# A change to a kernel

A Trainium2 kernel in raw Bass. Each change is traced through the code before it is run; then its result is given, and at the end why.

## The inputs

From the reference program:

~~~python
D_MODEL = 1024
BATCH = 1
SEQ = 512
DEPTH = 1
D_CONV = D_MODEL
CONV_A_WIDTH = 31
D_RNN = 1536
N_RNN_HEADS = 16
RNN_HEAD_DIM = D_RNN // N_RNN_HEADS
CONV_B_WIDTH = 4
LRU_C = 8.0
D_FF = 4 * D_MODEL
EPS = 1e-6
SPLITS = (D_CONV, D_CONV, D_RNN, D_RNN, D_MODEL, D_MODEL)
D_IN = sum(SPLITS)
DEPTH_2 = 2
N_A_LAYERS = DEPTH_2 // 2
N_B_LAYERS = DEPTH_2 - N_A_LAYERS
HGRN_EXPAND = 128
HGRN_HEADS = D_MODEL // HGRN_EXPAND
HGRN_DK = HGRN_EXPAND
HGRN_DV = D_MODEL // HGRN_HEADS
HGRN_CHUNK = 64
MLA_HEADS = 16
MLA_NOPE = 128
MLA_ROPE = 64
MLA_V = 128
MLA_Q_LORA = 256
MLA_KV_LORA = 256
ROPE_THETA = 10000.0
QBLOCK = 128
D_FF_2 = 4 * D_MODEL
_drawn_inputs = setup_inputs
def setup_inputs(seed=0):
    out = dict(first_inputs(seed))
    for name, value in second_inputs(seed + 1).items():
        if name != "x":
            out[name + "_2"] = value
    return out
def setup_inputs(seed=0):
    import zlib
    import numpy as np
    out = dict(_drawn_inputs(seed))
    spreads = {}
    factors = {'g_mix': 4.281,
     'conv_a_b': 2.858,
     'ln_g': 5.279,
     'ln_b': 6.024,
     'b_rg_a': 8.0,
     'b_rg_x': 8.0,
     'g_mlp': 2.754,
     'hgrn_norm_2': 3.411,
     'hgrn_g_norm_2': 4.615,
     'mla_norm_2': 8.0,
     'mla_q_norm_2': 8.0,
     'kv_in_norm_2': 8.0,
     'kv_norm_2': 8.0,
     'final_norm_2': 8.806,
     'mlp_norm_2': 3.877}
    for name, (base, spread) in spreads.items():
        noise = np.random.default_rng([zlib.crc32(name.encode()), seed]).standard_normal(out[name].shape)
        drawn = base * np.exp(spread * noise) if base else spread * noise
        out[name] = __import__('jax').numpy.asarray(drawn.astype(out[name].dtype))
    for name, factor in factors.items():
        out[name] = (out[name] * factor).astype(out[name].dtype)
    return out
~~~

## The kernel

This version passes the check below. Parts that the changes do not touch are left out, as marked.

~~~python
from contextlib import ExitStack
import numpy as np
import concourse.bass as bass
from concourse import mybir
P = 128
T = 512
TB = T // P
D = 1024
KD = D // P
D_RNN = 1536
RT = D_RNN // P
TAPS_A = 31
# ... lines 13 to 15 left out
NOPE, ROPE = 128, 64
# ... lines 17 to 19 left out
SCALE = float(NOPE + ROPE) ** -0.5
# ... lines 21 to 58 left out
FIRST = {}
_at = 0
for _name, _n in CHUNKS:
    FIRST[_name] = _at
# ... lines 63 to 68 left out
def build_program(nc, a, out):
    ctx = ExitStack()
    with ctx:
        top = [nc.sbuf_base + (-nc.sbuf_base) % 32]
        def place(name, shape, dt, at=None):
            size = int(np.prod(shape[1:])) * (1 if dt == U8 else 4)
            where = top[0] if at is None else at
            if at is None:
                top[0] += size + (-size) % 32
            return nc.alloc_sbuf_tensor_at(name, list(shape), dt, offset=where), where
        def sem(name):
            return ctx.enter_context(nc.semaphore(name))
        raw, _ = place("raw", [P, 2, 2048], F32)
        w_hi, _ = place("w_hi", [P, 2, 2048], F32R)
        w_lo, _ = place("w_lo", [P, 2, 2048], F32R)
        vec, _ = place("vec", [P, N_COLUMNS], F32)
        ident, _ = place("ident", [P, P], F32)
        ones, _ = place("ones", [P, P], F32)
        small, _ = place("small", [P, 128], F32)
        tmp, a_tmp = place("tmp", [P, 4, T], F32)
        rst, a_rst = place("rst", [P, 2, T], F32)
        X, _ = place("X", [P, KD, T], F32)
        XH, a_xh = place("XH", [P, KD, T], F32R)
        XL, _ = place("XL", [P, KD, T], F32R)
        S = top[0]
        TILE = T * 4
        x_tm, _ = place("x_tm", [P, TB, D], F32, S)
        CO, _ = place("CO", [P, KD, T], F32, S)
        MH, _ = place("MH", [P, KD, T], F32R, S)
        V, _ = place("V", [P, RT, T], F32, S + 8 * TILE)
        VGH, _ = place("VGH", [P, RT, T], F32R, S + 8 * TILE)
        G, _ = place("G", [P, RT, T], F32, S + 20 * TILE)
        VGL, _ = place("VGL", [P, RT, T], F32R, S + 20 * TILE)
        XBR_MORE = RT * 4 * 4
        XBR, _ = place("XBR", [P, RT, 4 + T], F32, S + 20 * TILE)
        SBG, _ = place("SBG", [P, KD, T], F32, S + 32 * TILE + XBR_MORE)
        ML, _ = place("ML", [P, KD, T], F32R, S + 32 * TILE + XBR_MORE)
        XHU, _ = place("XHU", [P, KD, T], F32R, S + 8 * TILE)
        XLU, _ = place("XLU", [P, KD, T], F32R, S + 32 * TILE + XBR_MORE)
        GA, _ = place("GA", [P, KD, T], F32, S + 40 * TILE + XBR_MORE)
        M, _ = place("M", [P, KD, T], F32, S + 40 * TILE + XBR_MORE)
        PAD = TAPS_A - 1
        UP, _ = place("UP", [P, 2, PAD + T], F32, a_tmp)
        VH, _ = place("VH", [P, 3, T], F32R, S + 32 * TILE + XBR_MORE)
        VL, _ = place("VL", [P, 3, T], F32R, S + 35 * TILE + XBR_MORE)
# ... lines 114 to 117 left out
        at_end = S + 48 * TILE + XBR_MORE
        FH, _ = place("FH", [P, KD, T], F32R, S)
        FL, _ = place("FL", [P, KD, T], F32R, S + KD * TILE)
        base = S
        OH, _ = place("OH", [P, KD, T], F32R, base)
        OL, _ = place("OL", [P, KD, T], F32R, base + 8 * TILE)
# ... lines 124 to 133 left out
        at_h, made = base + 16 * TILE, []
# ... lines 135 to 139 left out
        AH, _ = place("AH", [P, HEADS_M, T], F32R, a_xh)
        AL, _ = place("AL", [P, HEADS_M, T], F32R, S)
        base = S + 16 * TILE
        KN, _ = place("KN", [P, 4, T], F32, base)
        QN, _ = place("QN", [P, 4, T], F32, base + 4 * TILE)
        VT, _ = place("VT", [P, TB, 512], F32, base + 8 * TILE)
# ... lines 146 to 154 stand in the diff
        neg_t, _ = place("neg_t", [P, P], F32, base + 27 * TILE + 512)
        CKH, _ = place("CKH", [P, 2, T], F32R, base + 28 * TILE)
        CKL, _ = place("CKL", [P, 2, T], F32R, base + 30 * TILE)
        CQH, _ = place("CQH", [P, 2, T], F32R, a_tmp)
        CQL, _ = place("CQL", [P, 2, T], F32R, a_tmp + 2 * TILE)
        CQ, _ = place("CQ", [P, 8, T], F32, S + 8 * TILE)
        CK, _ = place("CK", [P, 8, T], F32, S)
        XH2, _ = place("XH2", [P, KD, T], F32R, base)
        XL2, _ = place("XL2", [P, KD, T], F32R, base + 8 * TILE)
        y_tm, _ = place("y_tm", [P, TB, D], F32, S)
        assert max(at_end, at_h, base + 32 * TILE) <= nc.sbuf_usable_end, (
            max(at_end, at_h, base + 32 * TILE) - nc.sbuf_usable_end)
        ps = ctx.enter_context(nc.psum_tensor("ps", [P, 8, T], F32))
# ... lines 168 to 171 left out
        parts_in = sem("parts_in")
        consts_in = sem("consts_in")
        x_in = [sem(f"x_in_{n}") for n in range(4)]
        ident_in = sem("ident_in")
        out_done = sem("out_done")
        S_ = {}
        def s_(name):
            if name not in S_:
                S_[name] = sem(name)
            return S_[name]
        taken_over = {
# ... lines 183 to 190 stand in the diff
            return s_(taken_over[name][0]), value + taken_over[name][1]
        kinds = {
            "norm": ["n_mix"],
            "scaled": ["n_mlp0", "n_hg", "n_mlp1", "n_mla", "n_kv", "n_mlp2"],
            "small": ["cq", "ckv"],
            "mlp": ["mlp0", "mlp1", "mlp2"],
            "sum": ["wo", "hwo", "mwo"],
        }
        kind_of = {n: kind for kind, stages in kinds.items() for n in stages}
        def signals(n, what):
            if kind_of[n] == "norm":
                return {"sq": TB, "mean": 1, "ln": 1, "inv": 1}.get(what, KD)
            if kind_of[n] == "scaled":
                if what in ("hi", "lo"):
                    return KD
                return 0 if n in ("n_hg", "n_mla") else {"sq": KD, "add": KD - 1, "mean": 1, "ln": 1, "inv": 1}[what]
# ... lines 207 to 218 left out
        def dcol(name, k):
            return vec[:, bass.ds(k + COLUMN[name], 1)]
# ... lines 221 to 230 left out
        class Count:
            def __init__(self, eng, name):
                self.eng, self.sem, self.at = eng, s_(name), 0
            def put(self, instruction):
                instruction.then_inc(self.sem, 1)
                self.at = self.at + 1
                return self.at
            def wait(self, value=None):
                self.eng.wait_ge(self.sem, self.at if value is None else value)
        def inverse_act(act, n, width, dst=None):
            act.activation(rst[:, 0], ps[:, 7], ACT.Ln, bias=col("eps"), scale=1.0 / width).then_inc(sig(n, "ln"), 1)
# ... lines 242 to 244 left out
        def norm_dve(dve, n, gain, between):
            for k in range(KD + 1):
# ... lines 247 to 253 left out
                if k >= 1:
                    dve.wait_ge(*at(n, "hi", k))
                    dve.tensor_tensor(XL[:, k - 1], tmp[:, 2 + (k - 1) % 2], XH[:, k - 1].bitcast(F32),
                                      ALU.subtract).then_inc(sig(n, "lo"), 1)
        def scaled_act(act, n, k, ready, gain, off=0, xh=XH):
            act.wait_ge(*ready)
            act.activation(xh[:, k], X[:, k], ACT.Copy, scale=col(gain, off + k)).then_inc(sig(n, "hi"), 1)
        def square_act(act, n, k):
            if k >= 4:
                act.wait_ge(*at(n, "add", k - 4 + (k == 4)))
# ... lines 264 to 268 left out
        def scaled_dve(dve, n, k, gain, off=0, xh=XH, xl=XL):
            dve.wait_ge(*at(n, "hi", k + 1))
            dve.scalar_tensor_tensor(xl[:, k], X[:, k], col(gain, off + k), xh[:, k].bitcast(F32), ALU.mult,
                                     ALU.subtract).then_inc(sig(n, "lo"), 1)
        def square_dve(dve, n, k):
# ... lines 274 to 276 left out
            if k >= 2:
                dve.wait_ge(*at(n, "add", k - 1))
            dve.tensor_tensor(rst[:, 0], rst[:, 0] if k >= 2 else tmp[:, 0], tmp[:, k % 4], ALU.add)\
                .then_inc(sig(n, "add"), 1)
        def squares_pe(pe, n):
            pe.wait_ge(*at(n, "add", KD - 1))
            pe.matmul(ps[:, 7], ones[:], rst[:, 0], start=True, stop=True).then_inc(sig(n, "mean"), 1)
        block = ctx.enter_context(nc.Block())
        @block.sync
        def _(sp):
            sp.dma_start(ident[:], a["ident"]).then_inc(ident_in, 16)
            sp.dma_start(vec[:], a["vectors"]).then_inc(consts_in, 16)
            def load_x(h):
                cols = slice(h * 256, h * 256 + 256)
                sp.dma_start(x_tm[:, :, cols], a["x"][:, :, cols].rearrange("b (t p) d -> p (b t) d", p=P)).then_inc(x_in[h], 16)
            def slot_free(c):
                sp.wait_ge(lo_done, c + 1)
# ... lines 294 to 301 left out
            def load1(c, s, w, col0, kt):
                slot_free(c)
                v = raw[:, s, 0:kt * P].rearrange("p (k n) -> p k n", k=kt)
                for h in range(2):
                    sp.dma_start(v[:, h * kt // 2:(h + 1) * kt // 2],
                                 w[h * kt * P // 2:(h + 1) * kt * P // 2, bass.ds(col0, P)]
                                 .rearrange("(k p) n -> p k n", p=P)).then_inc(raw_in[s], 16)
# ... lines 309 to 315 left out
            sp.dma_start(ones[:], a["ones"]).then_inc(consts_in, 16)
# ... lines 317 to 326 left out
            with sp.Fori(0, 4) as i:
                for s in range(2):
                    load1(2 * i + c + s, s, a["w_b_out"], i * 256 + P * s, RT)
            sp.wait_ge(s_("lru_done"), 3 + RT)
            sp.dma_start(X[:], x_keep).then_inc(s_("x_back"), 16)
            c = FIRST["ya"]
            with sp.Fori(0, 2) as i:
                for s in range(2):
                    load8(2 * i + c + s, s, a["w_a_out"], i * 512 + 256 * s)
            c = FIRST["wo"]
            with sp.Fori(0, 2) as i:
                for s in range(2):
                    load8(2 * i + c + s, s, a["w_o"], i * 512 + 256 * s)
            def load_mlp(c, up, down):
                with sp.Fori(0, 4) as q:
                    with sp.Fori(0, 2) as i:
                        for s in range(2):
                            load8(8 * q + 2 * i + c + s, s, up, q * Q_FF + i * 512 + 256 * s)
                    with sp.Fori(0, 2) as i:
                        for s in range(2):
                            load8(8 * q + 2 * i + c + 4 + s, s, down, i * 512 + 256 * s, q * Q_FF)
            load_mlp(FIRST["mlp0"], a["w_1"], a["w_2"])
            c = FIRST["hg"]
            with sp.Fori(0, HEADS_H) as h:
                for s, ws in enumerate((("hgrn_w_q_2", "hgrn_w_f_2"), ("hgrn_w_g_2", "hgrn_w_i_2"))):
                    slot_free(2 * h + c + s)
                    sp.sem_inc(s_("slot_seen"), 1)
                    v = raw[:, s].rearrange("p (k n) -> p k n", k=8)
                    for n, w in enumerate(ws):
                        sp.dma_start(v[:, :, n * P:(n + 1) * P],
                                     a[w][:, bass.ds(h * P, P)].rearrange("(k p) n -> p k n", p=P)).then_inc(raw_in[s], 16)
            c = FIRST["hwo"]
            with sp.Fori(0, 2) as i:
                for s in range(2):
                    load8(2 * i + c + s, s, a["hgrn_w_o_2"], i * 512 + 256 * s)
            load_mlp(FIRST["mlp1"], a["mlp_w_up_2"][0], a["mlp_w_down_2"][0])
            c = FIRST["kvq"]
            load8(c, 0, a["mla_w_dq_2"], 0)
            load1(c + 1, 1, a["kv_w_dkv_2"], 0, 8)
            load1(c + 2, 0, a["kv_w_dkv_2"], P, 8)
            slot_free(c + 3)
            v = raw[:, 1, 0:8 * P].rearrange("p (k n) -> p k n", k=8)
            for h in range(2):
                sp.dma_start(v[:, :, h * ROPE:(h + 1) * ROPE],
# ... lines 371 to 396 stand in the diff
            for half in range(2):
                for b, (ready, n) in enumerate((("y_act", 1), ("y_dve", 1), ("y_act", 2), ("y_dve", 2))):
                    sp.wait_ge(s_(ready), 2 * half + n)
                    cols = slice(512 * half, 512 * half + 512)
                    sp.dma_start(out[0, b * P:(b + 1) * P, cols], y_tm[:, b, cols]).then_inc(out_done, 16)
            sp.wait_ge(out_done, 16 * 2 * TB)
        @block.gpsimd
        def _(pool):
            pool.sem_inc(lo_done, 2)
            def split_lo(c, s):
                pool.wait_ge(hi_done, c + 1)
                pool.tensor_tensor(w_lo[:, s], raw[:, s], w_hi[:, s].bitcast(F32), ALU.subtract)\
                    .then_inc(lo_done, 1)
            with pool.Fori(0, N_CHUNKS // 2) as i:
# ... lines 411 to 413 left out
        def _(act):
            def split_hi(c, s):
                act.wait_ge(raw_in[s], 16 * (c - s) + 32)
                act.wait_ge(halves, 2 * c + 2)
                act.activation(w_hi[:, s], raw[:, s], ACT.Copy).then_inc(hi_done, 1)
            split_hi(0, 0)
            act.wait_ge(consts_in, 32)
            act.sem_inc(s_("z_evac"), 4)
            for k in range(KD):
                act.wait_ge(s_("x_turned"), k + 1)
                act.activation(XHU[:, k], ps[:, X_BANKS[k]], ACT.Copy, scale=col("g_mix", k)).then_inc(s_("xu_hi"), 1)
# ... lines 425 to 433 left out
            act.activation(small[:, 100:104], small[:, 96:100], ACT.Ln, bias=col("eps"), scale=1.0 / D)\
                .then_inc(sig(n, "ln"), 1)
            act.wait_ge(*at(n, "ln", 1))
            act.activation(small[:, 104:108], small[:, 100:104], ACT.Exp, scale=-0.5).then_inc(sig(n, "inv"), 1)
            act.wait_ge(s_("lam_abs"), 2)
            act.activation(small[:, 24:36], small[:, 12:24], ACT.Exp, scale=-1.0).then_inc(s_("lam_e"), 1)
# ... lines 440 to 448 left out
            def scaled_hi(ks):
                for k in ks:
                    act.wait_ge(*at("n_mix", "t", k + 1))
                    act.activation(XH[:, k], tmp[:, 2 + k % 2], ACT.Copy).then_inc(sig("n_mix", "hi"), 1)
# ... lines 453 to 463 left out
            def z_act(c, kind, i):
                dst, off, func, bias = KINDS[kind]
                if (kind, i) == ("gb", 0):
                    act.wait_ge(s_("v_done"), RT)
                if kind == "sa":
                    act.wait_ge(s_("u_done"), 2 * i + 2)
# ... lines 470 to 498 left out
            def roots_act(i):
                for j in range(3):
                    act.activation(LR_S[j], LR_S[j], ACT.Sqrt, scale=-1.0).then_inc(s_("lru_s"), 1)
# ... lines 502 to 514 left out
            act.activation(rst[:, 1], ps[:, 7], ACT.Copy, scale=1.0 / D).then_inc(s_("mu_done"), 1)
# ... lines 516 to 524 left out
            act.activation(rst[:, 0], ps[:, 7], ACT.Ln, bias=col("eps"), scale=1.0 / D).then_inc(s_("ln_inv"), 1)
            act.wait_ge(s_("ln_inv"), 1)
            act.activation(rst[:, 1], rst[:, 0], ACT.Exp, scale=-0.5).then_inc(s_("ln_inv"), 1)
# ... lines 528 to 531 left out
            for k in range(KD):
                act.wait_ge(s_("ln_u"), k + 1)
                act.activation(XH[:, k], CO[:, k], ACT.Copy).then_inc(s_("uh_done"), 1)
# ... lines 535 to 537 left out
            for j in range(4):
                split_hi(c + j + 2, j % 2)
                for t in (2 * j, 2 * j + 1):
                    act.wait_ge(s_("m_done"), t + 1)
                    act.activation(MH[:, t], M[:, t], ACT.Copy).then_inc(s_("mh_done"), 1)
# ... lines 543 to 583 left out
            def after_mlp0(k):
                act.wait_ge(*at("mlp0", "dn", 28 + k + 1))
                act.activation(XH[:, k], X[:, k], ACT.Copy, scale=small[:, 48 + k:49 + k]).then_inc(sig("n_hg", "hi"), 1)
# ... lines 587 to 589 left out
                act.activation(tmp[:, 2 + k % 2], X[:, k], ACT.Square, scale=col("g_final", k)).then_inc(s_("f_sq"), 1)
# ... lines 591 to 594 left out
            for n in range(2):
# ... lines 596 to 601 left out
                act.activation(FR[:] if n == 0 else rst[:, 1], rst[:, n], ACT.Exp, scale=-0.5).then_inc(s_("f_r"), 1)
            c = FIRST["hg"]
            def gates_act(h, first=False):
# ... lines 605 to 607 left out
                act.activation(HF[:], HF[:], ACT.Identity, scale=small[:, bass.ds(h + 112, 1)],
                               bias=small[:, bass.ds(h + 88, 1)]).then_inc(s_("hf_f"), 1)
# ... lines 610 to 613 left out
                act.activation(HK[:], HF[:], ACT.Identity, scale=-1.0, bias=ones[:, 0:1]).then_inc(s_("hk_done"), 1)
# ... lines 615 to 635 left out
            def root_out(h):
                act.wait_ge(s_("h_mean"), h + 1)
                act.activation(rst[:, 0], ps[:, 7], ACT.Ln, bias=col("eps"), scale=1.0 / P).then_inc(s_("h_ms"), 1)
                act.wait_ge(s_("h_ms"), h + 2)
                act.activation(rst[:, 1], rst[:, 0], ACT.Exp, scale=-0.5).then_inc(s_("h_inv"), 1)
            def out_act(h):
                act.wait_ge(s_("h_t2"), h + 1)
                act.activation(OH[:, bass.ds(h, 1)], tmp[:, 1:2], ACT.Copy).then_inc(s_("oh_done"), 1)
            def head_act(h, n, more=True, first=False):
# ... lines 645 to 652 left out
                act.activation(HV[:, n].rearrange("p b v -> p (b v)"), ps[:, 5], ACT.Copy).then_inc(s_("h_v"), 1)
                act.wait_ge(s_("h_kt"), h + 1)
                act.activation(HKT[:].rearrange("p b d -> p (b d)"), ps[:, 7, 0:384], ACT.Copy).then_inc(s_("h_kt_c"), 1)
# ... lines 656 to 666 left out
            act.sem_inc(s_("h_ms"), 1)
# ... lines 668 to 678 left out
            act.dma_start(cos_t[:], a["cos"]).then_inc(consts_in, 16)
            act.dma_start(sin_t[:], a["sin"]).then_inc(consts_in, 16)
            act.dma_start(swap_t[:], a["swap"]).then_inc(consts_in, 16)
# ... lines 682 to 686 left out
            c = FIRST["kvq"]
# ... lines 688 to 697 left out
            def small_rest(n, W, hi):
                act.wait_ge(*at(n, "mean", 1))
                inverse_act(act, n, LORA, W[:, 6])
                if n == "ckv":
                    split_hi(c + 5, 1)
                for k in range(2):
                    act.wait_ge(*at(n, "t", k + 1))
                    act.activation(hi[:, k], W[:, 2 + k], ACT.Copy).then_inc(sig(n, "hi"), 1)
            small_squares("cq", CQ)
            split_hi(c + 3, 1)
            small_rest("cq", CQ, CQH)
            split_hi(c + 4, 0)
            act.sem_inc(att("a_exp", 0)[0], 4)
            act.sem_inc(att("a_ptc", 0)[0], 2)
            small_squares("ckv", CK)
            small_rest("ckv", CK, CKH)
            c = FIRST["att"]
            def queries_act(i, heads):
                for h in heads:
                    act.wait_ge(*att("qn_mm", 4 * i + h + 1))
                    act.activation(QN[:, h], ps[:, h], ACT.Copy, scale=SCALE).then_inc(att("qn_done", 0)[0], 1)
            def values_out(i, blocks):
                for b in blocks:
                    if b < TB - 1:
                        act.wait_ge(*att("vt_mm", 3 * i + b + 1))
                    else:
                        act.wait_ge(halves, half_at(2 * i + c + 1, 1))
                    act.activation(VT[:, b], ps[:, 4 + b], ACT.Copy).then_inc(att("vt_done", 0)[0], 1)
# ... lines 726 to 732 stand in the diff
                split_hi(2 * i + c + 2, 0)
                values_out(i, range(2))
                def exps(h, blocks):
                    for b in blocks:
                        act.wait_ge(*att("a_max", 16 * i + 4 * h + b + 1))
# ... lines 738 to 741 left out
                def turned(h, blocks):
                    for b in blocks:
                        act.wait_ge(*att("a_pt", 16 * i + 4 * h + b + 9))
                        act.wait_ge(*att("a_pv", 4 * i + h + 1))
                        act.activation(PT[:, rows(b)], ps[:, 4 + b % 2, 0:(b + 1) * P], ACT.Copy).then_inc(att("a_ptc", 0)[0], 1)
                def out_hi(h):
                    act.wait_ge(*att("a_pv", 4 * i + h + 2))
                    act.activation(AH[:, bass.ds(4 * i + h, 1)], ps[:, 6:7], ACT.Copy).then_inc(att("ah_done", 0)[0], 1)
# ... lines 750 to 769 left out
            with act.Fori(0, 3) as i:
                head_group(i)
            head_group(3, more=False)
            sum_act("mwo", 8, "n_mlp2", "mlp_norm_2", 8, XH2)
            def after_mlp2(k):
# ... lines 775 to 778 left out
                act.activation(X[:, k], X[:, k], ACT.Copy, scale=col("final_norm_2", k)).then_inc(s_("y_gain"), 1)
# ... lines 780 to 785 left out
            act.activation(small[:, 100:104], small[:, 96:100], ACT.Exp, scale=-0.5).then_inc(s_("y_inv"), 1)
# ... lines 787 to 792 left out
        def _(dve):
# ... lines 794 to 802 left out
            def low_half(k):
                dve.wait_ge(s_("xu_hi"), k + 1)
                dve.scalar_tensor_tensor(XLU[:, k], ps[:, X_BANKS[k]], col("g_mix", k), XHU[:, k].bitcast(F32), ALU.mult,
                                         ALU.subtract).then_inc(s_("xu_lo"), 1)
# ... lines 807 to 842 left out
            dve.scalar_tensor_tensor(ch, rr, -8.0, nl, ALU.mult, ALU.add).then_inc(s_("ch_done"), 1)
# ... lines 844 to 846 left out
            dve.tensor_copy(rst[:, 1], ps[:, 7]).then_inc(s_("r_row"), 1)
            dve.wait_ge(s_("r_row"), 1)
            SCALED = [CO[:, 0], CO[:, 1], GA[:, 0], GA[:, 1]] + [XBR[:, j, 4:4 + T] for j in range(4)]
            def columns_scaled(ns):
                for n in ns:
                    dve.wait_ge(halves, half_at(n // 2, n % 2))
                    dve.tensor_tensor(SCALED[n], ps[:, n % 4], rst[:, 1], ALU.mult).then_inc(s_("z_scaled"), 1)
# ... lines 854 to 861 left out
            def gated(i):
                for n in range(2):
                    t = 2 * i + n
                    dve.wait_ge(ev, evacuated("g", t))
                    dve.tensor_tensor(UP[:, n, PAD:PAD + T], CO[:, t], GA[:, t], ALU.mult).then_inc(s_("u_done"), 1)
            def conv_a(i, taps):
                base = i * (2 * TAPS_A + 2)
                for tap in taps:
                    for n in range(2):
# ... lines 871 to 873 left out
                        src = UP[:, n, tap:tap + T]
                        w = col("conv_a_w", t * TAPS_A + tap)
                        if tap == 0:
                            dve.wait_ge(s_("u_done"), t + 1)
                            dve.tensor_scalar(acc, src, w, col("conv_a_b", t), ALU.mult, ALU.add).then_inc(cs, 1)
                        elif tap == 1:
                            dve.tensor_scalar(acc, src, w, None, ALU.mult).then_inc(cs, 1)
                        else:
                            dve.wait_ge(cs, base + 2 * (tap - 2) + n + 1)
                            dve.scalar_tensor_tensor(dst, src, w, acc, ALU.mult, ALU.add).then_inc(cs, 1)
            def conv_a_out(i):
                base = i * (2 * TAPS_A + 2)
                for n in range(2):
                    t = 2 * i + n
                    dve.wait_ge(cs, base + 2 * (TAPS_A - 1) + n + 1)
                    dve.tensor_tensor(CO[:, t], ps[:, 4 + n], CO[:, t], ALU.add).then_inc(cs, 1)
                dve.wait_ge(cs, base + 2 * TAPS_A + 2)
            def conv_b(i):
                for k in range(TAPS_B):
                    for j in range(4):
                        t = 4 * i + j
                        src = XBR[:, t, 1 + k:1 + k + T]
# ... lines 896 to 899 left out
                        if k == 0:
# ... lines 901 to 903 left out
                            dve.tensor_scalar(acc, src, w, col("conv_b_b", t), ALU.mult, ALU.add).then_inc(part, 1)
# ... lines 905 to 1007 left out
                dve.tensor_tensor(XL[:, k], CO[:, k], XH[:, k].bitcast(F32), ALU.subtract).then_inc(s_("ul_done"), 1)
# ... lines 1009 to 1016 left out
                    dve.tensor_tensor(M[:, t], M[:, t], SBG[:, t], ALU.add).then_inc(s_("m_done"), 1)
                for t in (2 * j, 2 * j + 1):
                    dve.wait_ge(s_("mh_done"), t + 1)
                    dve.tensor_tensor(ML[:, t], M[:, t], MH[:, t].bitcast(F32), ALU.subtract).then_inc(s_("ml_done"), 1)
# ... lines 1021 to 1082 left out
            def after_mlp0(k):
                dve.wait_ge(*at("n_hg", "hi", k + 1))
                dve.scalar_tensor_tensor(XL[:, k], X[:, k], small[:, 48 + k:49 + k], XH[:, k].bitcast(F32), ALU.mult,
                                         ALU.subtract).then_inc(sig("n_hg", "lo"), 1)
# ... lines 1087 to 1106 left out
            dve.tensor_scalar(small[:, 112:120], small[:, 88:96], -1.0, 1.0, ALU.mult, ALU.add).then_inc(s_("h_ready"), 1)
# ... lines 1108 to 1112 left out
            dve.tensor_tensor(rst[:, 1], rst[:, 1], FR[:], ALU.mult).then_inc(s_("f_sums"), 1)
# ... lines 1114 to 1122 left out
            def levels_dve(h, levels):
                for l in levels:
# ... lines 1125 to 1127 left out
                    dve.sem_inc(s_("h_g_seen"), 1)
# ... lines 1129 to 1136 left out
            def states_dve(h, n):
                dve.wait_ge(s_("h_st"), h + 1)
                for b_ in range(3):
# ... lines 1140 to 1142 left out
                    else:
                        dve.wait_ge(s_("h_s"), 3 * h + b_)
                        dve.scalar_tensor_tensor(HS[:, b_], HS[:, b_ - 1], HEB[:, n, b_ * P + P - 1:b_ * P + P], st,
                                                 ALU.mult, ALU.add).then_inc(s_("h_s"), 1)
# ... lines 1147 to 1149 left out
            def scan_dve(h):
                dve.wait_ge(s_("h_ln"), h + 1)
                dve.tensor_tensor_scan(HF[:], reset[:], HF[:], 0.0, ALU.mult, ALU.add).then_inc(s_("h_scan"), 1)
# ... lines 1153 to 1158 left out
            def decays_dve(h, levels):
                for l in levels:
# ... lines 1161 to 1164 left out
                    dve.tensor_tensor(ev[:, :, 0], ref, bv[:, :, 0], ALU.subtract).then_inc(s_("h_arg"), 1)
                    dve.tensor_tensor(ev[:, :, 1], bv[:, :, 1], ref, ALU.subtract).then_inc(s_("h_arg"), 1)
# ... lines 1167 to 1184 left out
            def keep_dve(s):
                dve.wait_ge(lo_done, FIRST["hwo"] + s + 3)
# ... lines 1187 to 1189 left out
            def head_dve(h, n, more=True):
# ... lines 1191 to 1221 left out
                dve.tensor_tensor(OL[:, bass.ds(h, 1)], tmp[:, 1:2], OH[:, bass.ds(h, 1)].bitcast(F32), ALU.subtract)\
                    .then_inc(s_("ho_done"), 1)
                dve.scalar_tensor_tensor(X[:, bass.ds(h, 1)], X[:, bass.ds(h, 1)], dcol("g_final", h),
                                         FR[:].rearrange("p (a t) -> p a t", a=1), ALU.mult, ALU.mult)
            dve.sem_inc(s_("h_t1"), 1)
# ... lines 1227 to 1234 left out
            with dve.Fori(0, HEADS_H // 2 - 1) as i:
# ... lines 1236 to 1248 left out
            c = FIRST["kvq"]
            def small_copy(n, W, bank, ready):
                for k in range(2):
                    dve.wait_ge(halves, ready[k])
                    dve.tensor_tensor(W[:, k], ps[:, bank + k], rst[:, 1], ALU.mult).then_inc(sig(n, "c"), 1)
            def small_norm_dve(n, W, gain, hi, lo):
                dve.wait_ge(*at(n, "inv", 1))
                for k in range(2):
                    dve.scalar_tensor_tensor(W[:, 2 + k], W[:, k], col(gain, k), W[:, 6], ALU.mult, ALU.mult)\
                        .then_inc(sig(n, "t"), 1)
                for k in range(2):
                    dve.wait_ge(*at(n, "hi", k + 1))
                    dve.tensor_tensor(lo[:, k], W[:, 2 + k], hi[:, k].bitcast(F32), ALU.subtract).then_inc(sig(n, "lo"), 1)
            small_copy("cq", CQ, 0, [half_at(c), half_at(c)])
# ... lines 1263 to 1296 stand in the diff
                        dg = ps[:, b, b * P:(b + 1) * P]
                        dve.wait_ge(*att("a_qk", t + 1))
                        dve.tensor_tensor(dg, dg, neg_t[:], ALU.add).then_inc(att("a_mask", 0)[0], 1)
                        dve.wait_ge(*att("a_mask", t + 1))
                        dve.tensor_reduce(small[:, 100 + b:101 + b], ps[:, b, 0:(b + 1) * P], AX, ALU.max, negate=True)\
                            .then_inc(att("a_max", 0)[0], 1)
                def scale_rows(h, blocks):
                    for b in blocks:
# ... lines 1305 to 1310 left out
                def out_lo(h):
                    dve.wait_ge(*att("ah_done", 4 * i + h + 1))
                    dve.tensor_tensor(AL[:, bass.ds(4 * i + h, 1)], ps[:, 6:7], AH[:, bass.ds(4 * i + h, 1)].bitcast(F32),
                                      ALU.subtract).then_inc(att("al_done", 0)[0], 1)
# ... lines 1315 to 1327 left out
            sum_scaled("mwo", 1, att("al_done", 1 + HEADS_M), "n_mlp2", "mlp_norm_2", 8, XH2, XL2)
            def after_mlp2(k):
# ... lines 1330 to 1334 left out
                dve.tensor_tensor(rst[:, 0], rst[:, 0] if k >= 2 else tmp[:, 0], tmp[:, k % 4], ALU.add)\
# ... lines 1336 to 1343 left out
        def _(pe):
            pe.sem_inc(halves, 4)
# ... lines 1346 to 1379 left out
            def turn_x(k):
                pe.wait_ge(x_in[k // 2], 16)
# ... lines 1382 to 1435 left out
            def band_pe(c, i):
                chunk_in(c)
                pe.wait_ge(s_("vl_done"), 3 * i + 3)
# ... lines 1439 to 1556 left out
            c_o = FIRST["hwo"]
# ... lines 1558 to 1704 left out
            one_tile(c + 2, 0, 5, XH2, XL2, middle=lambda: small_norm_pe("cq", CQ))
            pe.wait_ge(*at("mlp1", "dn", 36))
            one_tile(c + 3, 1, 2, XH2, XL2, middle=lambda: small_norm_pe("ckv", CK))
            c = FIRST["att"]
            pe.wait_ge(*at("cq", "lo", 2))
            pe.sem_inc(att("a_pt", 0)[0], 8)
            pe.sem_inc(att("a_pv", 0)[0], 1)
# ... lines 1712 to 1720 left out
            def head_group(i, more=True):
# ... lines 1722 to 1726 left out
                for h in range(4):
                    if h == 0:
                        pe.wait_ge(*at("ckv", "lo", 2))
                    pe.wait_ge(*att("qn_done", 4 * i + h + 1))
                    mm = product(ps[:, h], part(w_hi, 1, h * P, 2, 512, P), part(w_lo, 1, h * P, 2, 512, P),
# ... lines 1732 to 1754 stand in the diff
                        pe.wait_ge(*att("a_pm", t + 1))
                        pe.wait_ge(*att("a_ptc", t + 1))
                        if h == 0 and b < 2:
                            pe.wait_ge(*att("vt_done", 4 * i + b + 1))
                        for j in range(b + 1):
# ... lines 1760 to 1762 left out
                def weigh(h):
                    pe.wait_ge(*att("al_done", 4 * i + h + 1))
                    pe.wait_ge(*att("vt_done", 4 * i + 4))
                    for b in range(TB):
                        pe.wait_ge(*att("a_ptc", 16 * i + 4 * h + b + 3))
                        for j in range(b + 1):
                            mm = pe.matmul(ps[:, 6, b * P:(b + 1) * P], VT[:, j, h * P:(h + 1) * P],
                                           PT[:, rows(b)][:, j * P:(j + 1) * P], start=j == 0, stop=j == b)
# ... lines 1771 to 1777 stand in the diff
                    if b < TB - 1:
                        mm.then_inc(att("vt_mm", 0)[0], 1)
                    else:
                        mm.then_inc(halves, 1)
                for h in range(3):
# ... lines 1783 to 1803 left out
            def first_of_out(ks):
                chunk_in(FIRST["mwo"])
# ... lines 1806 to 1808 left out
                        pe.wait_ge(*att("a_exp", 4 + 64 - 3))
                    pe.wait_ge(*att("al_done", 2 + k))
                    mm = product(ps[:, 0], [h[k]], [l[k]], [AH[:, k]], [AL[:, k]], start=k == 0, stop=k == HEADS_M - 1)
                    if k in (7, 15):
                        mm.then_inc(halves, 1)
# ... lines 1814 to 1820 stand in the diff
            head_group(3, more=False)
            first_of_out(range(11, HEADS_M))
            single(FIRST["mwo"], 16, lambda v: at("mwo", "x", v), AH, AL, begun=1)
            mlp_pe("mlp2", XH2, XL2)
            def turn_back(n):
# ... lines 1826 to 1836 left out
            for b in range(TB):
                t = slice(b * P, (b + 1) * P)
                pe.matmul(ps[:, 7, b:b + 1], rst[:, 0, t], ones[:, 0:1], start=True, stop=False)
# ... lines 1840 to 1849 left out
def rotary():
    half = ROPE // 2
    inv_freq = np.float32(10000.0) ** (-np.arange(half, dtype=np.float32) / np.float32(half))
# ... lines 1853 to 1855 left out
    swap[np.arange(P), np.arange(P) ^ half] = 1.0
# ... lines 1857 to 1909 left out
~~~

## The check

Each version is built for the chip and then run in the instruction-level simulator with its race detector on. The run must end, and the outputs must be finite and agree with the reference within bounds. A version can fail by a data race, a semaphore race, a deadlock, NaN or inf, wrong values, a read of memory that it has not written, or a refusal by the build. The simulator fills memory that was never written with NaN and refuses most reads of bytes that still belong to an earlier tile.

## Change 1, to the kernel above

~~~diff
--- before.py
+++ after.py
@@ -146,9 +146,12 @@
         TRIANGLE = TB * (TB + 1) // 2 * P
         PM, _ = place("PM", [P, 2, TRIANGLE], F32, base + 12 * TILE)
         PT, _ = place("PT", [P, TRIANGLE], F32, base + 17 * TILE)
-        QR, _ = place("QR", [P, 4, T], F32, base + 20 * TILE)
-        KR, _ = place("KR", [P, T], F32, base + 24 * TILE)
-        KR_ODD, _ = place("KR_ODD", [P, T], F32, a_rst + TILE)
+        QS, _ = place("QS", [P, 4, T], F32R, base + 20 * TILE)
+        KRH, _ = place("KRH", [P, T], F32R, base + 24 * TILE)
+        KRL, _ = place("KRL", [P, T], F32R, a_rst + TILE)
+        QRAW, _ = place("QRAW", [P, 2, T], F32, S + 12 * TILE)
+        QSW, _ = place("QSW", [P, 2, T], F32, S + 14 * TILE)
+        QLO, _ = place("QLO", [P, 2, T], F32R, S + 14 * TILE)
         cos_t, _ = place("cos_t", [P, T], F32, base + 25 * TILE)
         sin_t, _ = place("sin_t", [P, T], F32, base + 26 * TILE)
         swap_t, _ = place("swap_t", [P, P], F32, base + 27 * TILE)
@@ -183,8 +186,8 @@
             "a_exp": ("lru_b", RT), "a_mask": ("lru_e", RT), "a_max": ("lru_iv", RT),
             "a_pm": ("lru_m1", RT), "a_pt": ("lru_r", 0), "a_ptc": ("lru_s", RT), "a_pv": ("lru_t", RT),
             "a_qk": ("lru_x", 0), "a_rs": ("vg_hi", RT), "ah_done": ("vg_t", RT), "al_done": ("vh_done", RT),
-            "kn_done": ("vl_done", RT), "qn_done": ("gb_zz", 0), "qr_a": ("gb_p", 0),
-            "qr_done": ("gb_th", 0), "qr_raw": ("gb_g", 0), "qr_swap": ("u_done", KD),
+            "kn_done": ("vl_done", RT), "qn_done": ("m_done", KD), "qr_a": ("mh_done", KD),
+            "qr_done": ("ml_done", KD), "qr_raw": ("ul_done", KD), "qr_swap": ("u_done", KD),
             "vt_done": ("x_fm", KD), "qn_mm": ("xc_sq", KD), "vt_mm": ("xc_add", KD - 1),
         }
         def att(name, value):
@@ -371,26 +374,44 @@
                              a["kv_w_dkv_2"][:, LORA:LORA + ROPE].rearrange("(k p) n -> p k n", p=P))\
                     .then_inc(raw_in[1], 16)
             c = FIRST["att"]
-            with sp.Fori(0, 4) as i:
+            src = a["mla_w_uq_2"].rearrange("(k p) (h n) -> k p h n", p=P, n=NOPE + ROPE)
+            def load_queries(i):
                 slot_free(2 * i + c)
-                src = a["mla_w_uq_2"].rearrange("(k p) (h n) -> k p h n", p=P, n=NOPE + ROPE)
                 for k in range(2):
                     sp.dma_start(raw[:, 0, k * 512:(k + 1) * 512].rearrange("p (h n) -> p h n", h=4),
-                                 src[k][:, bass.ds(i * 4, 4), 0:NOPE]).then_inc(parts_in, 16)
+                                 src[k][:, 4 * i:4 * i + 4, 0:NOPE]).then_inc(parts_in, 16)
                     sp.dma_start(raw[:, 0, 1024 + k * 256:1280 + k * 256].rearrange("p (h n) -> p h n", h=4),
-                                 src[k][:, bass.ds(i * 4, 4), NOPE:NOPE + ROPE]).then_inc(parts_in, 16)
+                                 src[k][:, 4 * i:4 * i + 4, NOPE:NOPE + ROPE]).then_inc(parts_in, 16)
                 sp.wait_ge(parts_in, i * 64 + 64)
                 sp.sem_inc(raw_in[0], 32)
+            def load_latent(i):
                 slot_free(2 * i + c + 1)
-                sp.sem_inc(s_("slot_seen"), 1)
                 for h, w in enumerate(("kv_w_uk_2", "kv_w_uv_2")):
                     sp.dma_start(raw[:, 1, h * 1024:(h + 1) * 1024].rearrange("p (k n) -> p k n", k=2),
-                                 a[w][:, bass.ds(i * 512, 512)].rearrange("(k p) n -> p k n", p=P))\
+                                 a[w][:, 512 * i:512 * i + 512].rearrange("(k p) n -> p k n", p=P))\
                         .then_inc(raw_in[1], 16)
-            c = FIRST["mwo"]
-            with sp.Fori(0, 4) as i:
-                for s in range(2):
-                    load1(2 * i + c + s, s, a["mla_w_o_2"], i * 256 + P * s, 16)
+            def cross_queries(i):
+                half = ROPE // 2
+                for p in range(2):
+                    sp.wait_ge(*att("qr_raw", 2 * i + p + 1))
+                    for r in range(0, P, half):
+                        s = r ^ half
+                        sp.dma_start(QSW[r:r + half, p], QRAW[s:s + half, p]).then_inc(x_in[p], 16)
+                for p in range(2):
+                    sp.wait_ge(*att("qr_done", 2 * i + p + 1))
+                    sp.dma_start(QS[ROPE:P, 2 * p].bitcast(F32), QLO[0:ROPE, p].bitcast(F32)).then_inc(x_in[2 + p], 16)
+                    sp.dma_start(QS[0:ROPE, 2 * p + 1].bitcast(F32), QLO[ROPE:P, p].bitcast(F32)).then_inc(x_in[2 + p], 16)
+            load_queries(0)
+            load_latent(0)
+            for i in range(3):
+                load_queries(i + 1)
+                load_latent(i + 1)
+                cross_queries(i)
+            c_o = FIRST["mwo"]
+            for n in range(8):
+                load1(n + c_o, n % 2, a["mla_w_o_2"], P * n, 16)
+                if n == 1:
+                    cross_queries(3)
             load_mlp(FIRST["mlp2"], a["mlp_w_up_2"][1], a["mlp_w_down_2"][1])
             for s in range(2):
                 load8(N_CHUNKS + s, s, a["mlp_w_down_2"][1], 512 + 256 * s, 3 * Q_FF)
@@ -726,7 +747,7 @@
             def head_group(i, more=True):
                 for h in range(2):
                     act.wait_ge(halves, half_at(2 * i + c, 1))
-                    act.activation(QR[:, 2 + h], ps[:, 4 + h], ACT.Copy, scale=SCALE).then_inc(att("qr_raw", 0)[0], 1)
+                    act.activation(QRAW[:, h], ps[:, 4 + h], ACT.Copy, scale=SCALE).then_inc(att("qr_raw", 0)[0], 1)
                 for h in range(4):
                     act.wait_ge(halves, half_at(2 * i + c + 1, 0))
                     act.activation(KN[:, h], ps[:, h], ACT.Copy).then_inc(att("kn_done", 0)[0], 1)
@@ -1263,34 +1284,41 @@
             small_norm_dve("cq", CQ, "mla_q_norm_2", CQH, CQL)
             small_copy("ckv", CK, 4, [half_at(c + 1), half_at(c + 2)])
             dve.wait_ge(halves, half_at(c + 3))
-            dve.tensor_tensor(QR[:, 2], ps[:, 2], rst[:, 1], ALU.mult).then_inc(s_("kr_raw"), 1)
+            dve.tensor_tensor(CQ[:, 7], ps[:, 2], rst[:, 1], ALU.mult).then_inc(s_("kr_raw"), 1)
+            small_norm_dve("ckv", CK, "kv_norm_2", CKH, CKL)
             dve.wait_ge(consts_in, 32 + 32 + 64)
             dve.wait_ge(s_("kr_raw"), 1)
             kc = chain
-            kc.put(dve.tensor_tensor(KR[:], QR[:, 2], cos_t[:], ALU.mult))
-            small_norm_dve("ckv", CK, "kv_norm_2", CKH, CKL)
+            kc.put(dve.tensor_tensor(CK[:, 5], CQ[:, 7], cos_t[:], ALU.mult))
             dve.wait_ge(s_("kr_swap"), 1)
             kc.put(dve.tensor_tensor(CK[:, 7], ps[:, 6], sin_t[:], ALU.mult))
             kc.wait()
-            kc.put(dve.tensor_tensor(KR[:], KR[:], CK[:, 7], ALU.add))
+            kc.put(dve.tensor_tensor(CK[:, 5], CK[:, 5], CK[:, 7], ALU.add))
             kc.wait()
-            kc.put(dve.memset(KR_ODD[0:ROPE], 0.0))
-            kc.put(dve.tensor_copy(KR_ODD[ROPE:P], KR[ROPE:P]))
+            kc.put(dve.tensor_copy(KRH[:], CK[:, 5]))
             kc.wait()
-            kc.put(dve.memset(KR[ROPE:P], 0.0))
+            kc.put(dve.tensor_tensor(KRL[:], CK[:, 5], KRH[:].bitcast(F32), ALU.subtract))
             kc.wait()
             dve.wait_ge(*at("ckv", "lo", 2))
             dve.wait_ge(*at("cq", "lo", 2))
             dve.sem_inc(att("al_done", 0)[0], 1)
             with dve.Fori(0, 4) as i:
-                for h in range(2):
-                    dve.wait_ge(*att("qr_raw", 2 * i + h + 1))
-                    dve.wait_ge(*att("qr_swap", 2 * i + h + 1))
-                    dve.tensor_tensor(rst[:, 0], ps[:, 6 + h], sin_t[:], ALU.mult).then_inc(att("qr_a", 0)[0], 1)
-                    dve.tensor_tensor(QR[:, h], QR[:, 2 + h], cos_t[:], ALU.mult).then_inc(att("qr_a", 0)[0], 1)
-                    dve.wait_ge(*att("qr_a", 4 * i + 2 * h + 2))
-                    dve.tensor_tensor(QR[:, h], QR[:, h], rst[:, 0], ALU.add).then_inc(att("qr_done", 0)[0], 1)
-                    dve.wait_ge(*att("qr_done", 2 * i + h + 1))
+                qa = att("qr_a", 0)[0]
+                for p in range(2):
+                    n = 12 * i + 6 * p
+                    dve.wait_ge(*att("qr_raw", 2 * i + p + 1))
+                    dve.tensor_tensor(rst[:, 0], QRAW[:, p], cos_t[:], ALU.mult).then_inc(qa, 1)
+                    dve.wait_ge(x_in[p], 64 * i + 80)
+                    dve.tensor_tensor(QSW[:, p], QSW[:, p], sin_t[:], ALU.mult).then_inc(qa, 1)
+                    dve.wait_ge(*att("qr_a", n + 2))
+                    dve.tensor_tensor(QRAW[:, p], rst[:, 0], QSW[:, p], ALU.add).then_inc(qa, 1)
+                    dve.wait_ge(*att("qr_a", n + 3))
+                    dve.tensor_copy(QS[:, 2 * p], QRAW[:, p]).then_inc(qa, 1)
+                    dve.wait_ge(*att("qr_a", n + 4))
+                    dve.tensor_copy(QS[ROPE:P, 2 * p + 1], QS[ROPE:P, 2 * p].bitcast(F32)).then_inc(qa, 1)
+                    dve.tensor_tensor(QLO[:, p], QRAW[:, p], QS[:, 2 * p].bitcast(F32), ALU.subtract).then_inc(qa, 1)
+                    dve.wait_ge(*att("qr_a", n + 6))
+                    dve.sem_inc(att("qr_done", 0)[0], 1)
                 def row_max(h, blocks):
                     for b in blocks:
                         t = 16 * i + 4 * h + b
@@ -1732,23 +1760,33 @@
                                  tiles(CKH, 2), tiles(CKL, 2))
                     if h == 0:
                         pe.wait_ge(*att("al_done", 4 * i + 1))
-                        for pair_ in range(2):
-                            pe.wait_ge(*att("qr_raw", 2 * i + pair_ + 1))
-                            pe.matmul(ps[:, 6 + pair_], swap_t[:], QR[:, 2 + pair_], start=True, stop=True)\
-                                .then_inc(att("qr_swap", 0)[0], 1)
+                        pe.wait_ge(*att("qr_raw", 2 * i + 2))
                 mm.then_inc(halves, 1)
                 def values(b):
                     return product_x(ps[:, 4 + b], part(w_hi, 1, 1024, 2, 512, 512), part(w_lo, 1, 1024, 2, 512, 512),
                                      [CKH[:, k, b * P:(b + 1) * P] for k in range(2)],
                                      [CKL[:, k, b * P:(b + 1) * P] for k in range(2)])
                 def scores(h, blocks=range(TB)):
-                    kr = (KR, KR_ODD)[h % 2]
-                    for b in blocks:
+                    def nope(b):
                         n = (b + 1) * P
                         pe.wait_ge(*att("a_exp", 16 * i + 4 * h + b + 1))
                         pe.matmul(ps[:, b, 0:n], QN[:, h, b * P:n], KN[:, h, 0:n], start=True, stop=False)
-                        pe.matmul(ps[:, b, 0:n], QR[:, h // 2, b * P:n], kr[:, 0:n], start=False, stop=True)\
+                    def rope(b):
+                        n = (b + 1) * P
+                        if h % 2 == 0 and b == 0:
+                            pe.wait_ge(x_in[2 + h // 2], 32 * i + 48)
+                        pe.matmul(ps[:, b, 0:n], QS[:, h, b * P:n], KRH[:, 0:n], start=False, stop=False)
+                        pe.matmul(ps[:, b, 0:n], QS[:, h, b * P:n], KRL[:, 0:n], start=False, stop=True)\
                             .then_inc(att("a_qk", 0)[0], 1)
+                    if h == 0:
+                        for b in blocks:
+                            nope(b)
+                        for b in blocks:
+                            rope(b)
+                    else:
+                        for b in blocks:
+                            nope(b)
+                            rope(b)
                 def turn(h, blocks):
                     for b in blocks:
                         t = 16 * i + 4 * h + b
@@ -1771,7 +1809,6 @@
                     mm.then_inc(att("a_pv", 0)[0], 1)
                 for b in range(TB):
                     if b == 2:
-                        pe.wait_ge(*att("qr_done", 2 * i + 2))
                         pe.wait_ge(*att("kn_done", 4 * i + 4))
                         scores(0)
                     mm = values(b)
@@ -1814,7 +1851,7 @@
             queries_pe(0, range(2))
             pe.wait_ge(consts_in, 32 + 32 + 64)
             pe.wait_ge(s_("kr_raw"), 1)
-            pe.matmul(ps[:, 6], swap_t[:], QR[:, 2], start=True, stop=True).then_inc(s_("kr_swap"), 1)
+            pe.matmul(ps[:, 6], swap_t[:], CQ[:, 7], start=True, stop=True).then_inc(s_("kr_swap"), 1)
             queries_pe(0, range(2, 4))
             with pe.Fori(0, 3) as i:
                 head_group(i)
~~~

### Trace

1. Hunks in order.
 - Placement: QR, KR, KR_ODD go. QS (F32R, base+20..24 TILE), KRH (base+24), KRL (rst[:, 1]), QRAW (S+12..14), QSW and QLO (both S+14..16) come.
 - `taken_over`: qn_done, qr_a, qr_done and qr_raw move to m_done, mh_done, ml_done and ul_done, each offset KD.
 - SP: the attention loop is unrolled, `slot_seen` goes, and `cross_queries` adds DMAs on x_in[0..3].
 - ACT: the rope queries go to QRAW.
 - DVE: the raw rope key goes to CQ[:, 7], the ckv norm moves ahead of the cosine multiply, and the query rotation is rewritten.
 - PE: the query swap matmuls go, scores use QS with KRH and KRL, the `qr_done` wait goes, and the key swap reads CQ[:, 7].

2. Space. QS and KRH take exactly the bytes of QR and KR, and KRL those of KR_ODD. QRAW, QSW and QLO lie in S+12..16 TILE, so there is no growth. CQ starts at S+8 TILE with 8 tiles, so QRAW = CQ[:, 4:6] and QSW = QLO = CQ[:, 6:8]. AL covers S..S+16, so AL[:, 12..15] covers QRAW and QSW. These three overlaps need an order.

3. Renamed semaphores. m_done rises once per t over 8 tiles, as do mh_done and ml_done, so offset 8 = KD is right. The loop header around `ul_done` is left out; its index k over an 8-tile CO fits 8. qr_a gains six per p: the first multiply, the sine multiply, add, QS copy, odd copy and QLO. With n = 12i + 6p, the waits at n+2, n+3, n+4 and n+6 match; i=0,p=1 starts at 6, i=3,p=1 at 42 and ends at 48. qr_done reaches 2i+p+1 through `dve.sem_inc` after the n+6 wait.

4. DMA counts. load_x leaves each x_in at 16. Four 32-partition copies add 64 to x_in[p] per group: 16+64(i+1) = 64i+80, the value DVE awaits. Two copies add 32 to x_in[2+p]: 16+32(i+1) = 32i+48, the value PE awaits. Every wait is for the full total, so the warning in the Trainium skill's page "DMA: Bandwidth & Descriptors" about several DMAs on one semaphore does not bite. Groups i and i+1 do not mix, because cross_queries(i+1) waits for qr_raw of group i+1.

5. Does the new SP order deadlock? cross_queries(0) stands behind load_queries(1) and load_latent(1), whose slot_free needs the low splits of the first two attention chunks. ACT issues their `split_hi(c + 4, 0)` and `split_hi(c + 5, 1)` before group 0. For group 3, the first two mwo loads need chunks split earlier, after which cross_queries(3) runs before the third load. The later latent split is in left-out lines, but nothing printed ties it to the same group's rotated query. The printed waits close no cycle. No waiter on `slot_seen` is printed.

6. Arithmetic. QS[:, 2p] first holds rounded rows for both heads; rows 64..127 are copied to QS[64:, 2p+1]; then DMAs replace QS[64:, 2p] with the even head's low part and write the odd head's low part to QS[0:64, 2p+1]. The rope key is loaded twice (`h * ROPE`), so KRH has the same 64 rows in both halves. The product is (hi+lo)·(KRH+KRL). The `r ^ half` copies match the `np.arange(P) ^ half` permutation. All QS rows are written before the x_in[2+p] wait.

7. Rotation hazards. The DMA reads QRAW before DVE overwrites it: x_in[p] precedes the sine multiply, and n+2 precedes the add. QLO overwrites QSW after n+3. The rst[:, 0] reuse at p=1 follows n+3 of p=0. QS rows 64.. are read by the odd copy and by QLO before n+6, ahead of the overwriting DMA. These close.

8. PE. Scores for h=0 open one accumulation group in each of banks 0..3 and then finish each; the banks differ, so the start flags do not clear one another. Values in banks 4 and 5 follow `att("qr_raw", 2 * i + 2)`. Banks 6 and 7 no longer carry a query swap, so dropping the qr_done wait there leaves no reader behind. AL[:, 14] and AL[:, 15] in group 3 are written after scores that waited for x_in[2] and x_in[3], so QLO's DMA reads are over.

9. First use of QSW in group 0. QSW[:, 0] is CQ[:, 6], the cq inverse. DVE reads it in small_norm_dve("cq"), and PE waits for `at("cq", "lo", 2)` before the queries, so that closes. QSW[:, 1] is CQ[:, 7], the raw rope key. Its readers are the PE swap matmul and DVE's `kc.put(dve.tensor_tensor(CK[:, 5], CQ[:, 7], cos_t[:], ALU.mult))`.

10. PE reader: the swap matmul stands before `queries_pe(0, range(2, 4))`. The final half of the query chunk comes from later PE work, since split_hi reuses the weight slot on that count. MATMULs complete in program order by the TensorE page of the Trainium skill. ACT waits `half_at(2 * i + c, 1)`, raises qr_raw, and SP waits for it. This closes.

11. DVE reader: what orders the cosine multiply before SP's write of QSW[:, 1]? Backwards: SP waits `att("qr_raw", 2)`; ACT raised it after the query half; PE produced that after cq lo, consts_in and kr_raw. kr_raw is raised by the instruction that writes CQ[:, 7], before the cosine multiply. So this path covers the write and not the read.

12. Other paths. ACT earlier ran small_rest("ckv"), which waits for ckv "t". After the change DVE issues small_norm_dve("ckv") first and the cosine multiply after it, so "t" and "lo" of ckv both lie before the read. In the old order the KR multiply stood before that norm, and ACT's wait on "t" put its later overwrite of QR[:, 2] behind the multiply. That cover is gone.

13. Later signals: kc's completion reaches others first through `dve.sem_inc(att("al_done", 0)[0], 1)`. PE waits for it in head_group at h == 0, after the queries whose half released ACT. SP's two slot waits go through Pool and ACT splits, not this multiply. The p=0 DMAs put no DVE wait before p=1's DMAs, and x_in[1] orders only what DVE does later. The bodies of queries_pe and part of ACT's group code are left out; no printed wait there covers the multiply.

14. Remaining places. CK[:, 5] and CK[:, 7] are written after ckv's inverse was awaited, so old squares are consumed. KRL replaces rst[:, 1] after the kr_raw multiply read it. DVE copies starting at partition 64 have legal starts, and the DMA sources and destinations are SBUF. No illegal operand is found.

15. Weighing: counts, layout, arithmetic and the SP order hold. The one open fault is DVE's read of CQ[:, 7] against SP's first DMA into QSW[:, 1] at the same bytes, S+15 TILE, with no printed chain between them. In time the read probably comes first, so values may come out right, but a detector that follows semaphore order should report it. The forecast is a data race, with the left-out query code as the remaining doubt.

Verdict before the run: it fails with a data race (chance of passing: 33 in 100).

### Result

The version failed with a data race.

~~~text
RaceCondition: Single-core race (core 0)
WRITE(QSW_111) without proper synchronization with prior op READ(CQ_121) which is DVE instruction #1357, but this WRITE is only synchronized with DVE instructions through #1354. The current op is SDMA packets on HWDGE queue of SP (qSPDynamicHW) engines 0,1,2,3,4,5,6,7,8,9,10,11,12,13,14,15 (#296 on engine 0).
Prior Instruction I-5982 : DVE TensorTensor wait:S[kr_raw]>=1 out=[dt.float32@CK_122_set+2560:[[4096, 128], [1, 512]]] in=[dt.float32@CQ_121_set+3584:[[4096, 128], [1, 512]], dt.float32@cos_t_113_set:[[512, 128], [1, 512]]] op=AluOpType.mult  update:S[chain]++1
Current Instruction I-639 :  SP DMACopy wait:S[ul_done]>=10 out=[dt.float32@QSW_111_set+512:[[1024, 32], [1, 512]]] in=[dt.float32@QRAW_110_set+33280:[[1024, 32], [1, 512]]] queue=qSPDynamicHW mode=Copy oob_is_err=True cce_op=AluOpType.bypass single_packet=False ant_dge_precooked=False  update:S[x_in_1]+=16
~~~

## Trying a fix

Steps 11 to 13 found it: DVE #1357 is the cosine multiply reading `CQ[:, 7]`; the DMA behind `ul_done` >= 10 (KD + 2) writes `QSW[:, 1]`, synchronized only through #1354. SP needs the multiply's completion; `al_done` 1, raised after `kc.wait()`, supplies it and leaves `CK[:, 5]` alone.

~~~diff
--- before.py
+++ after.py
@@ -392,4 +392,6 @@
                         .then_inc(raw_in[1], 16)
             def cross_queries(i):
+                if i == 0:
+                    sp.wait_ge(*att("al_done", 1))
                 half = ROPE // 2
                 for p in range(2):
~~~

DVE counts the multiply on `chain`, waits for it, then raises `al_done`; SP now waits for 13 there before any swap DMA. Later `out_lo` increments follow the counted one. Everything DVE needs for that signal rests on loads SP issued earlier, so no cycle appears. No count or space changes. The remaining risk is another race in the rewritten rotation or in left-out query code that the first one hid. Chance of passing: 80 in 100.

The patched version passed the check.

The pass confirms that SP's wait for `al_done` orders the cosine multiply before the swap DMAs; the patched version was not run on a chip. It cures the fault, but asks more than the one read needs: group 0's p=0 copies wait too, and all of the copies wait for the whole rope-key rotation, of which on DVE only the cosine multiply reads `CQ[:, 7]`. The forecast's claim about loads and cycles leans partly on left-out PE and ACT lines. It is also too broad as stated: the rotation needs `cos_t`, `sin_t` and `swap_t`, which ACT loads, not SP; ACT issues those loads before the attention groups, so they add no cycle in the printed code.

## Why change 1 failed

The rule, which the message applies, is that where one engine reads bytes and another engine or a DMA overwrites them, a chain of waits, explicit drains and in-order work must lead from each such read to the overwrite; a chain from the write that filled them is not enough. Before the change, ACT's wait on ckv "t" was that chain. On a chip nothing printed in the failing version enforces the order either; how far the read comes before the DMA was not measured, and whether data is ever lost was not run.

The trace in hindsight. Step 11 decided it, and steps 12 and 13 removed the remaining paths. Recounted, the sums of steps 3 and 4 hold: 16 + 64 = 80, 16 + 32 = 48, and six qr_a increments per p ending at 48. Steps 5, 10 and 13 leaned on left-out PE and ACT lines; the result settles the doubt of step 13, since no hidden wait covered the multiply. The patched version keeps the DMA counts and load order of steps 4 and 5 and passes. Step 13 had already named the signal that the patch uses.

To carry over. When a change moves an engine's read behind instructions whose signals others wait on, or lets another engine or a DMA write over the read bytes, trace back from the waits ahead of that overwrite to the read itself, not only to the write that filled the bytes.
